# A change to a kernel

A Trainium2 kernel in raw Bass. Each change is traced through the code before it is run; then its result is given, and at the end why.

## The inputs

From the reference program:

~~~python
D_MODEL = 1024
BATCH = 1
SEQ = 2048
DEPTH = 2
N_A_LAYERS = DEPTH // 2
N_B_LAYERS = DEPTH - N_A_LAYERS
A_HEADS = 8
A_DK = 128
A_DV = 128
A_QK = A_HEADS * A_DK
A_V = A_HEADS * A_DV
A_CONV = 4
A_CONV_CH = 2 * A_QK + A_V
A_CHUNK = 64
A_IN = 2 * A_QK + 2 * A_V + 2 * A_HEADS
B_HEADS = 16
B_DH = 64
B_W = B_HEADS * B_DH
B_BLOCK = 128
B_IN = 2 * B_W
KV_IN = 2 * B_W + B_HEADS
NORM_EPS = 1e-6
kernel_name = "yoco_gdn_fox_sandwich_adaln"
_drawn_inputs = setup_inputs
def setup_inputs(seed: int = 0) -> dict:
    key = jax.random.key(seed)
    ks = iter(jax.random.split(key, 40))
    D = D_MODEL
    na, nb = N_A_LAYERS, N_B_LAYERS
    def nrm(shape, scale):
        return scale * jax.random.normal(next(ks), shape, jnp.float32)
    x = nrm((BATCH, SEQ, D), 1.0)
    c = nrm((BATCH, D), 1.0)
    a_mod_w = nrm((na, D, 3 * D), 0.5 * D ** -0.5)
    a_mod_b = nrm((na, 3 * D), 0.02)
    a_pre_g = 1.0 + nrm((na, D), 0.05)
    a_post_g = 1.0 + nrm((na, D), 0.05)
    a_w_in = nrm((na, D, A_IN), D ** -0.5)
    a_conv_w = nrm((na, A_CONV, A_CONV_CH), A_CONV ** -0.5)
    a_a_log = jnp.log(jax.random.uniform(next(ks), (na, A_HEADS), jnp.float32, 1.0, 16.0))
    dt = jnp.exp(jax.random.uniform(next(ks), (na, A_HEADS), jnp.float32, math.log(1e-3), math.log(0.1)))
    a_dt_bias = dt + jnp.log(-jnp.expm1(-dt))
    a_o_gain = 1.0 + nrm((na, A_DV), 0.05)
    a_w_out = nrm((na, A_V, D), A_V ** -0.5)
    kv_mod_w = nrm((D, 2 * D), 0.5 * D ** -0.5)
    kv_mod_b = nrm((2 * D,), 0.02)
    kv_norm_g = 1.0 + nrm((D,), 0.05)
    kv_w = jnp.concatenate([nrm((D, 2 * B_W), D ** -0.5), nrm((D, B_HEADS), 0.1 * D ** -0.5)], axis=1)
    kv_b_f = jax.random.uniform(next(ks), (B_HEADS,), jnp.float32, 1.0, 6.0)
    b_mod_w = nrm((nb, D, 3 * D), 0.5 * D ** -0.5)
    b_mod_b = nrm((nb, 3 * D), 0.02)
    b_pre_g = 1.0 + nrm((nb, D), 0.05)
    b_post_g = 1.0 + nrm((nb, D), 0.05)
    b_w_in = nrm((nb, D, B_IN), D ** -0.5)
    b_w_out = nrm((nb, B_W, D), B_W ** -0.5)
    return {"x": x, "c": c,
            "a_mod_w": a_mod_w, "a_mod_b": a_mod_b, "a_pre_g": a_pre_g, "a_post_g": a_post_g,
            "a_w_in": a_w_in, "a_conv_w": a_conv_w, "a_a_log": a_a_log, "a_dt_bias": a_dt_bias,
            "a_o_gain": a_o_gain, "a_w_out": a_w_out,
            "kv_mod_w": kv_mod_w, "kv_mod_b": kv_mod_b, "kv_norm_g": kv_norm_g, "kv_w": kv_w,
            "kv_b_f": kv_b_f,
            "b_mod_w": b_mod_w, "b_mod_b": b_mod_b, "b_pre_g": b_pre_g, "b_post_g": b_post_g,
            "b_w_in": b_w_in, "b_w_out": b_w_out}
def setup_inputs(seed=0):
    import zlib
    import numpy as np
    out = dict(_drawn_inputs(seed))
    spreads = {}
    factors = {'a_post_g': 3.306,
     'a_o_gain': 3.317,
     'kv_mod_b': 3.79,
     'kv_norm_g': 4.288,
     'b_mod_b': 2.873,
     'b_pre_g': 3.5,
     'b_post_g': 3.694}
    for name, (base, spread) in spreads.items():
        noise = np.random.default_rng([zlib.crc32(name.encode()), seed]).standard_normal(out[name].shape)
        drawn = base * np.exp(spread * noise) if base else spread * noise
        out[name] = __import__('jax').numpy.asarray(drawn.astype(out[name].dtype))
    for name, factor in factors.items():
        out[name] = (out[name] * factor).astype(out[name].dtype)
    return out
~~~

## The kernel

This version passes the check below. Parts that the changes do not touch are left out, as marked.

~~~python
from contextlib import ExitStack
from math import log
import concourse.bass as bass
from concourse import mybir
F32 = mybir.dt.float32
F32R = mybir.dt.float32r
BF16 = mybir.dt.bfloat16
U8 = mybir.dt.uint8
ALU = mybir.AluOpType
ACT = mybir.ActivationFunctionType
AX = mybir.AxisListType
P = 128
D = 1024
KC = D // P
SEQ = 2048
BLK = 512
NB = SEQ // BLK
NT = SEQ // P
AH = 8
BH = 16
DH = 64
# ... lines 22 to 33 left out
    def sb(self, name, shape, dt=F32):
        return self.ctx.enter_context(self.nc.sbuf_tensor(f"{self.name}_{name}", shape, dt))
    def ps(self, name, shape, dt=F32):
        return self.ctx.enter_context(self.nc.psum_tensor(f"{self.name}_{name}", shape, dt))
    def sem(self, name):
        self.sems.append(self.nc.alloc_semaphore(f"{self.name}_{name}"))
        return self.sems[-1]
# ... lines 41 to 46 left out
        self.eng, self.sem, self.base, self.n = eng, sem, 0, 0
# ... lines 48 to 52 left out
    def wait(self):
        self.eng.wait_ge(self.sem, self.base + self.n)
# ... lines 55 to 59 left out
def begin(nc, c, weights, s_mod, x, s_xnT):
    pieces = [(w, b, j) for w, b in weights for j in range(w.shape[1] // D)]
    assert NT == 2 * len(pieces)
    QW, QS = D // 4, P // 4
    with Stage(nc, "st") as st:
        ccol, csil = st.sb("ccol", [P, KC]), st.sb("csil", [P, KC])
        w_sb = st.sb("w", [P, 3, KC, D])
# ... lines 67 to 69 left out
        w_in = [st.sem(f"w_in{s}") for s in range(3)]
        b_in, row_stored = ([st.pool_sem(f"{n}{s}") for s in range(2)] for n in ("b_in", "row_stored"))
        ident, eps = st.sb("ident", [P, P]), st.sb("eps", [P, 1])
        xt = st.sb("x", [P, 4, D])
        xn, outT = st.sb("xn", [P, 2, D]), st.sb("outT", [P, 2, D])
        junk = st.sb("junk", [P, D])
# ... lines 76 to 83 left out
        def _(sp):
# ... lines 85 to 91 left out
            for n, (w, b, j) in enumerate(pieces):
                if n >= 3:
                    sp.wait_ge(summed, 2 * (n - 2))
                sp.dma_start(w_sb[:, n % 3], w[:, j * D:(j + 1) * D].rearrange("(k p) f -> p k f", p=P))\
                  .then_inc(w_in[n % 3], 16)
# ... lines 97 to 100 left out
        def _(pool):
            pool.memset(eps[:, :], EPS).then_inc(eps_ok, 1)
            make_identity(pool, ident[:, :], ident_ok)
            for i in range(NT + 2):
                n, first = i // 2, i % 2 == 0
                if first:
                    if n >= 1:
                        pool.wait_ge(added, 4 * n)
                        pool.dma_start(s_mod[0, (n - 1) * D:n * D].rearrange("(q f) -> q f", f=QW), row[0:P:QS, (n - 1) % 2])\
                            .then_inc(row_stored[(n - 1) % 2], 16)
                    if n < len(pieces):
                        b, j = pieces[n][1:]
                        pool.dma_start(bias[0:P:QS, n % 2], b[j * D:(j + 1) * D].rearrange("(q f) -> q f", f=QW))\
# ... lines 114 to 122 left out
        def _(act):
# ... lines 124 to 127 left out
            for i in range(NT):
# ... lines 129 to 133 left out
                nc.scalar.activation(ss[:, i:i + 1], ss[:, i:i + 1], ACT.Ln, bias=eps[:, :], scale=1.0 / D)\
# ... lines 135 to 161 left out
        def _(pe):
            pe.wait_ge(ident_ok, 2)
            pe.wait_ge(c_ready, 1)
            for i in range(NT):
# ... lines 166 to 173 left out
                if half == 0:
                    pe.wait_ge(w_in[n % 3], 16 * (n // 3 + 1))
# ... lines 176 to 182 left out
class Modulated:
    def __init__(self, st, s_xnT, s_mod, gain, shift_at, scale_at, scratch):
        self.st, self.nc = st, st.nc
# ... lines 186 to 195 left out
    def load_columns(self, sp):
        sp.dma_start(self.cols[:, 0], self.gain).then_inc(self.cols_in, 16)
        for n, at in ((1, self.scale_at), (2, self.shift_at)):
            sp.dma_start(self.cols[:, n], self.mod[0, at:at + D].rearrange("(k p) -> p k", p=P),
                         allow_slow_non_contiguous=True).then_inc(self.cols_in, 16)
    def load(self, sp, parts):
        for m in parts:
            n, k = m // KC, m % KC
            if m >= self.n_slots:
                sp.wait_ge(self.made, m - self.n_slots + 1)
            sp.dma_start(self.slots[m % self.n_slots], self.src[k * P:(k + 1) * P, n * BLK:(n + 1) * BLK])\
              .then_inc(self.x_in[m % self.n_slots], 16)
# ... lines 208 to 210 left out
    def scale(self, act):
        a = self.nc.scalar
        act.wait_ge(self.cols_ok, 2)
        for m in range(NB * KC):
# ... lines 215 to 218 left out
            if m % 2 == 0:
                act.wait_ge(self.scaled, m + 1)
                a.activation(high, x, ACT.Copy).then_inc(self.rounded[0], 1)
# ... lines 222 to 227 left out
    def make(self, dve, parts):
        v = self.nc.vector
        for m in parts:
# ... lines 231 to 235 left out
            v.tensor_tensor(low, x, high.bitcast(F32), ALU.subtract).then_inc(self.made, 1)
def three_passes(nc, out, w_high, w_low, h_high, h_low):
    for k in range(KC):
        nc.tensor.matmul(out, w_high[:, k], h_high[:, k], start=k == 0, stop=False)
        nc.tensor.matmul(out, w_high[:, k], h_low[:, k], start=False, stop=False)
        ins = nc.tensor.matmul(out, w_low[:, k], h_high[:, k], start=False, stop=k == KC - 1)
    return ins
def deltanet_projection(nc, s_xnT, s_mod, a_pre_g, a_w_in, a_conv_w, s_qkv, s_zT, s_abT):
    TPI = 4
# ... lines 245 to 247 left out
    with Stage(nc, "pa") as st:
# ... lines 249 to 252 left out
        h = Modulated(st, s_xnT, s_mod, a_pre_g, 0, D, [x[:, n * BLK:(n + 1) * BLK] for x in (sq, sil) for n in range(NB)])
        wraw = st.sb("wraw", [P, KC, TPI * P])
        w_high = st.sb("w_high", [P, 2, KC, P], F32R)
        w_low = st.sb("w_low", [P, 2, KC, P], F32R)
# ... lines 257 to 262 left out
        taps_in, w_in, ab_in = st.sem("taps_in"), st.sem("w_in"), st.sem("ab_in")
        consts_set = st.sem("consts_set")
        w_split, bank_full, bank_free = st.sem("w_split"), st.sem("bank_full"), st.sem("bank_free")
# ... lines 266 to 269 left out
        def weights(i):
            return a_w_in[:, bass.ds(i * (TPI * P), TPI * P)].rearrange("(k p) f -> p k f", p=P)
        @block.sync
        def _(sp):
            h.load_columns(sp)
            h.load(sp, range(KC))
            sp.dma_start(wraw[:, :, :], weights(0)).then_inc(w_in, 16)
            h.load(sp, range(KC, NB * KC))
            sp.dma_start(taps[:, :, :], a_conv_w).then_inc(taps_in, 16)
            sp.dma_start(wab[:, :, :], a_w_in[:, 4 * D:4 * D + 2 * AH].rearrange("(k p) f -> p k f", p=P))\
              .then_inc(ab_in, 16)
            with sp.Fori(1, ITERS) as i:
                sp.wait_ge(w_split, i * TPI)
                sp.dma_start(wraw[:, :, :], weights(i)).then_inc(w_in, 16)
        def tensor_tile(pe, T, slot, norm_before):
            pe.wait_ge(w_split, T + 1)
            for n in range(NB):
                pe.wait_ge(h.made, (n + 1) * KC)
                pe.wait_ge(bank_free, T * NB + (n + 1))
                three_passes(nc, y[:, n], w_high[:, slot], w_low[:, slot], h.high[:, :, n * BLK:(n + 1) * BLK],
# ... lines 290 to 303 left out
        def split(dve, slot, raw, steps):
            steps.did(nc.vector.tensor_copy(w_high[:, slot, :, 0:raw.shape[2]], raw))
            steps.wait()
            nc.vector.tensor_tensor(w_low[:, slot, :, 0:raw.shape[2]], raw,
                                    w_high[:, slot, :, 0:raw.shape[2]].bitcast(F32), ALU.subtract).then_inc(w_split, 1)
        def vector_tile(dve, i, T, t, norm_before, convolve, steps):
            dve.wait_ge(bank_full, T * NB + NB)
            if t == 0:
                dve.wait_ge(w_in, (i + 1) * 16)
            if t == 2:
                dve.wait_ge(w_in, (i + 2) * 16)
            at = (t + 2) % TPI * P
            split(dve, t % 2, wraw[:, :, at:at + P], steps)
            post(dve, T, t % 2, norm_before, convolve, steps)
        def post(dve, T, slot, norm_before, convolve, steps):
# ... lines 319 to 321 left out
            if convolve:
                dve.wait_ge(bank_free, T * NB + 2 * NB)
                dve.wait_ge(silu_done, T + 1)
                for j in range(4):
                    x = ybuf[:, slot, j:j + SEQ]
                    w = taps[:, bass.ds(T, 1), j:j + 1].rearrange("p a b -> p (a b)")
# ... lines 328 to 334 left out
        def _(dve):
# ... lines 336 to 339 left out
            for s, credit in ((bank_free, NB), (convolved, 2), (silu_done, 1)):
                dve.sem_inc(s, credit)
# ... lines 342 to 345 left out
            dve.wait_ge(w_in, 16)
            for T in range(2):
                split(dve, T, wraw[:, :, T * P:(T + 1) * P], steps)
# ... lines 349 to 360 left out
            for T in range(QK_ITERS * TPI, ITERS * TPI):
# ... lines 362 to 365 left out
                elif t == 2:
                    dve.wait_ge(bank_full, T * NB + NB)
                    dve.wait_ge(ab_in, 16)
                    steps.did(nc.vector.memset(w_high[:, 0].bitcast(F32), 0.0))
                    steps.did(nc.vector.memset(w_low[:, 0].bitcast(F32), 0.0))
                    steps.wait()
                    split(dve, 0, wab[:, :, :], steps)
        def scalar_tile(act, T, slot, norm_before, kind, steps):
# ... lines 374 to 377 left out
            for n in range(NB):
                act.wait_ge(bank_full, T * NB + (n + 1))
                out, f, rows = {"z": (sil[:, n * BLK:(n + 1) * BLK], ACT.Silu, P),
                                "ab": (acc[0:2 * AH, n * BLK:(n + 1) * BLK], ACT.Copy, 2 * AH)}\
                    .get(kind, (ybuf[:, slot, 3 + n * BLK:3 + (n + 1) * BLK], ACT.Copy, P))
# ... lines 383 to 413 left out
        def _(pool):
            with pool.Fori(0, QK_ITERS * TPI) as T:
                pool.wait_ge(scaled, T + 1)
                pool.dma_start(s_qkv[bass.ds(T * P, P), :], sil[:, :]).then_inc(stored, 16)
# ... lines 418 to 430 left out
class Event:
    def __init__(self, st, name, per=2, credit=0):
        self.sem, self.per, self.credit = st.sem(name), per, credit
    def wait(self, eng, rnd, part, back=0):
        value = rnd * self.per + (part + 1 + self.credit - back * self.per)
        assert not isinstance(value, int) or value > 0
        eng.wait_ge(self.sem, value)
    def done(self, ins):
        return ins.then_inc(self.sem, 1)
    def give_credit(self, eng):
        if self.credit:
            eng.sem_inc(self.sem, self.credit)
def over_heads(mask, n):
    return mask.unsqueeze(1).to_broadcast([P, n, P])
def delta_rule(nc, s_qkv, s_zT, s_abT, a_log, dt_bias, o_gain, level_masks, s_g, s_uT):
# ... lines 446 to 451 left out
    with Stage(nc, "dr") as st:
# ... lines 453 to 469 left out
        R, VN, S, ON, U = (st.sb(n, [P, AH, C]) for n in ("R", "VN", "S", "ON", "U"))
# ... lines 471 to 477 left out
        dve_passed, pool_passed = st.sem("dve_passed"), st.sem("pool_passed")
# ... lines 479 to 491 left out
        def group(g):
            return slice(g * HG, (g + 1) * HG)
# ... lines 494 to 499 left out
        def load(sp, c, s):
            tok = bass.ds(c * C, C)
            sp.dma_start(gb[s][:, :, :], s_g[:, tok].unsqueeze(0).to_broadcast([P, AH, C])).then_inc(gb_in[s], 16)
            sp.dma_start(qkv[s][:, :, :], s_qkv[P:, tok].rearrange("(t p) s -> p t s", p=P)).then_inc(qkv_in[s], 16)
            sp.dma_start(z[s][:, :, :], s_zT[:, tok].rearrange("(t p) s -> p t s", p=P)).then_inc(z_in[s], 16)
        def store(sp, c):
            for g in range(2):
                out_ok.wait(sp, c, g)
                sp.dma_start(s_uT[g * HG * P:(g + 1) * HG * P, bass.ds(c * C, C)].rearrange("(h p) s -> p h s", p=P),
                             U[:, group(g)]).then_inc(stored[g], 16)
        @block.sync
        def _(sp):
# ... lines 512 to 521 left out
            for s in range(2):
                load(sp, s, s)
            for g in range(2):
                sp.sem_inc(stored[g], 16)
            with sp.Fori(0, NC // 2 - 1) as i:
                for s in range(2):
                    store(sp, i * 2 + s)
                    load(sp, i * 2 + (s + 2), s)
# ... lines 530 to 534 left out
        def _(pool):
# ... lines 536 to 555 left out
            with pool.Fori(0, NC) as c:
                for q in range(2):
                    tr_ok.wait(pool, c, q, back=1)
                    pool.sem_inc(pool_passed, 1)
# ... lines 560 to 563 left out
        def gates_vector(dve):
# ... lines 565 to 578 left out
            steps.did(v.scalar_tensor_tensor(btmp[:, :], braw[:, :], 0.0, btmp[:, :], ALU.min, ALU.subtract))
# ... lines 580 to 587 left out
            steps.did(v.tensor_tensor(cols[:, EKG], psX[:, 1, 0:NC * AH].rearrange("p (c h) -> p c h", h=AH), cols[:, G_], ALU.subtract))
            steps.did(v.tensor_copy(cols[:, EGL], psX[:, 1, 0:NC * AH].rearrange("p (c h) -> p c h", h=AH)))
            steps.wait()
            dve.sem_inc(tables, 1)
# ... lines 592 to 594 left out
            dve.sem_inc(tables, 1)
# ... lines 596 to 704 left out
        def arguments(dve, c, s, which):
            stt = nc.vector.scalar_tensor_tensor
            for h in which:
                stt(arg_a[:, h], gb[s][:, h], sd[s][:, GB_, h:h + 1], mask_a[:, :], ALU.subtract, ALU.add)
                ins = stt(arg_p[:, h], gb[s][:, h], sd[s][:, G_, h:h + 1], mask_p[:, :], ALU.subtract, ALU.add)
                if h % HG == HG - 1:
                    args.done(ins)
        def scalars(dve, c, s):
            scal_d.done(nc.vector.tensor_copy(sd[s][:, :, :], cols[:, :, bass.ds(c, 1)].rearrange("p k a h -> p k (a h)")))
# ... lines 714 to 720 left out
        def vector_chunk(dve, c, i, s, first, more):
# ... lines 722 to 729 left out
            for g in range(2):
# ... lines 731 to 735 left out
                dve.sem_inc(dve_passed, 1)
# ... lines 737 to 741 left out
            for l in range(1, LV):
                for g in range(2):
                    tt_ok.wait(dve, c, 2 * (l - 1) + g)
                    dve.sem_inc(dve_passed, 1)
                    level_ok.done(v.copy_predicated(TT[:, group(g)], over_heads(levels[:, 1, l], HG),
                                                    psTT[:, g].rearrange("p (h c) -> p h c", h=HG)))
                    if l < LV - 1:
                        t_ok.wait(dve, c, 2 * (l - 1) + g)
                        dve.sem_inc(dve_passed, 1)
# ... lines 751 to 790 left out
        def scalar_chunk(act, c, i, s, first, more):
            a = nc.scalar
            on_ok.wait(act, c, 1, back=1)
            scal_a.done(a.activation(sa[:, :, :], cols[:, :, bass.ds(c, 1)].rearrange("p k a h -> p k (a h)"), ACT.Copy))
            for l in range(1, LV):
                for g in range(2):
                    z_ok.wait(act, c, 2 * l + g)
                    z_copied.done(a.activation(flat(Z, g), psZ[:, g], ACT.Copy))
                if l in (2, 3):
# ... lines 800 to 802 left out
                    for h in heads(g):
                        ins = a.activation(k_hat[:, h], at(psX, g, h), ACT.Copy, scale=sa[:, EKG, h:h + 1])
# ... lines 805 to 807 left out
            for g in range(2):
                tr_ok.wait(act, c, g)
                vn_ok.done(a.activation(flat(VN, g), psZ[:, g], ACT.Copy))
            for g in range(2):
# ... lines 812 to 820 left out
                for h in heads(g):
                    ins = a.activation(ON[:, h], at(psT, g, h), ACT.Copy, scale=rstd[:, h:h + 1])
# ... lines 823 to 836 left out
        def _(dve):
            gates_vector(dve)
            dve.wait_ge(consts_in, 48)
            for n, x in enumerate((B, Z)):
                nc.vector.tensor_copy(levels[:, n], x[:, 0:LV]).then_inc(levels_set, 1)
            dve.wait_ge(levels_set, 2)
            scalars(dve, 0, 0)
            dve.wait_ge(gb_in[0], 16)
            arguments(dve, 0, 0, range(AH))
            over_chunks(dve, vector_chunk)
        @block.scalar
        def _(act):
            gates_scalar(act)
            act.wait_ge(gb_in[0], 16)
            for g in range(2):
# ... lines 852 to 861 stand in the diff
        xt, xo, xn, xT = (st.sb(n, [P, 2, D]) for n in ("xt", "xo", "xn", "xT"))
# ... lines 863 to 869 stand in the diff
        sp_passed, w_rounded = st.sem("sp_passed"), st.sem("w_rounded")
        ev = lambda n, per=1, credit=0: Event(st, n, per, credit)
        u_split, y_ok, r_ok, out_ok = ev("u_split"), ev("y_ok", credit=2), ev("r_ok"), ev("out_ok", credit=2)
        r2_ok, xn_ok, turned_ok, xT_ok = ev("r2_ok"), ev("xn_ok"), ev("turned_ok", credit=2), ev("xT_ok", credit=2)
        block = st.block()
        def loop(eng, first, body):
            with eng.Fori(0, NT // 2 - 1) as i:
                for s in range(2):
                    body(i * 2 + s, i, s, False)
            for c in range(NT - 2, NT):
                body(c, c // 2, c % 2, True)
        @block.gpsimd
        def _(pool):
            make_identity(pool, ident[:, :], ident_ok)
            nc.gpsimd.memset(eps[:, :], EPS).then_inc(ident_ok, 1)
            pool.dma_start(gate[:, :], s_mod[:, gate_at:gate_at + D].to_broadcast([P, D])).then_inc(rows_in, 16)
            pool.dma_start(post[:, :], post_g.to_broadcast([P, D])).then_inc(rows_in, 16)
            def load(c, s):
                pool.dma_start(u[:, s], s_uT.rearrange("(k p) t -> p k t", p=P)[:, :, bass.ds(c * P, P)]).then_inc(u_in[s], 16)
                pool.dma_start(xt[:, s], x[bass.ds(c * P, P), :]).then_inc(x_in[s], 16)
            for s in range(2):
                load(s, s)
            with pool.Fori(0, NT // 2 - 1) as i:
                for s in range(2):
                    out_ok.wait(pool, i * 2 + s, 0)
                    load(i * 2 + (s + 2), s)
# ... lines 896 to 904 stand in the diff
            def store(c, i, s, last):
                out_ok.wait(sp, c, 0)
                sp.sem_inc(sp_passed, 1)
                sp.dma_start(x_out[bass.ds(c * P, P), :], xo[:, s]).then_inc(x_stored[s], 16)
                if s_xnT is not None:
                    xT_ok.wait(sp, c, 0)
                    sp.sem_inc(sp_passed, 1)
                    sp.dma_start(s_xnT.rearrange("(k p) t -> p k t", p=P)[:, :, bass.ds(c * P, P)],
                                 xT[:, s].rearrange("p (k t) -> p k t", k=KC)).then_inc(t_stored[s], 16)
            loop(sp, 0, store)
            for s in range(2):
                sp.wait_ge(x_stored[s], 16 * (NT // 2 + 1))
                if s_xnT is not None:
                    sp.wait_ge(t_stored[s], 16 * (NT // 2 + 1))
        def project(pe, c, s):
            u_split.wait(pe, c, 0)
            out_ok.wait(pe, c, 0, back=2)
            for k in range(KC):
                for w, x in ((u_high, w_high), (u_high, w_low), (u_low, w_high)):
                    for half in range(2):
                        at = slice(half * BLK, (half + 1) * BLK)
                        ins = nc.tensor.matmul(y[:, s, at], w[:, s, k], x[:, k, at], start=k == 0 and w is u_high and x is w_high,
# ... lines 927 to 929 left out
        def _(pe):
            pe.wait_ge(w_split, KC)
# ... lines 932 to 940 left out
                        ins = nc.tensor.transpose(turned[:, s, k * P:(k + 1) * P], xn[:, s, k * P:(k + 1) * P], ident[:, :])
                    turned_ok.done(ins)
            loop(pe, 0, body)
        @block.vector
        def _(dve):
            v = nc.vector
            steps = Steps(dve, step)
            for e in (y_ok, out_ok, turned_ok, xT_ok):
                e.give_credit(dve)
            def split(c, i, s):
                dve.wait_ge(u_in[s], i * 16 + 16)
                steps.did(v.tensor_copy(u_high[:, s], u[:, s]))
                steps.wait()
                u_split.done(v.tensor_tensor(u_low[:, s], u[:, s], u_high[:, s].bitcast(F32), ALU.subtract))
            split(0, 0, 0)
# ... lines 956 to 962 stand in the diff
            PER = 3
            start = steps.n
            def body(c, i, s, last):
                steps.restart(c * PER + start)
                y_ok.wait(dve, c, 0)
                r_ok.wait(dve, c, 0)
                dve.wait_ge(x_stored[s], i * 16 + 16)
                steps.did(v.scalar_tensor_tensor(xo[:, s], y[:, s], ss[:, s], gate[:, :], ALU.mult, ALU.mult))
                dve.wait_ge(x_in[s], i * 16 + 16)
                steps.wait()
                out_ok.done(v.tensor_tensor(xo[:, s], xo[:, s], xt[:, s], ALU.add))
                if s_xnT is not None:
                    r2_ok.wait(dve, c, 0)
                    turned_ok.wait(dve, c, 0, back=2)
                    xn_ok.done(v.tensor_scalar(xn[:, s], xo[:, s], ss[:, 2 + s], None, ALU.mult))
                if not last:
                    y_ok.wait(dve, c, 0)
                    split(c + 2, i + 1, s)
                else:
                    dve.sem_inc(step, 1)
                    steps.n += 1
                if s_xnT is not None:
                    turned_ok.wait(dve, c, 0)
                    dve.wait_ge(t_stored[s], i * 16 + 16)
                    xT_ok.done(v.tensor_copy(xT[:, s], turned[:, s]))
                assert steps.n == 2
            PER = 2
            loop(dve, 0, body)
        @block.scalar
# ... lines 992 to 999 stand in the diff
            per = 5 if s_xnT is not None else 2
            def root(src, col, event, c):
                steps.did(a.activation(junk[:, col // 2], src, ACT.Square, accum_out=ss[:, col]))
                steps.wait()
                steps.did(a.activation(ss[:, col], ss[:, col], ACT.Ln, bias=eps[:, :], scale=1.0 / D))
                steps.wait()
                event.done(a.activation(ss[:, col], ss[:, col], ACT.Exp, scale=-0.5))
            def body(c, i, s, last):
                per = 2 if s_xnT is None else 4
                steps.restart(c * per)
                y_ok.wait(act, c, 0)
                out_ok.wait(act, c, 0, back=2)
                root(y[:, s], s, r_ok, c)
                if s_xnT is not None:
                    out_ok.wait(act, c, 0)
# ... lines 1015 to 1017 left out
def plain_projection(nc, name, s_xnT, s_mod, gain, shift_at, scale_at, w, first_scale, s_split, second, s_second,
                     gates=None):
    TPI = 4
    ITERS = 2 * D // P // TPI
# ... lines 1022 to 1024 left out
    with Stage(nc, name) as st:
# ... lines 1026 to 1028 left out
        wraw = st.sb("wraw", [P, KC, TPI * P])
        w_high, w_low = st.sb("w_high", [P, 2, KC, P], F32R), st.sb("w_low", [P, 2, KC, P], F32R)
# ... lines 1031 to 1034 left out
        w_in, g_in = st.pool_sem("w_in"), st.pool_sem("g_in")
        ident_ok, w_split = st.sem("ident_ok"), st.sem("w_split")
# ... lines 1037 to 1041 left out
        def weights(i):
            return w[:, bass.ds(i * (TPI * P), TPI * P)].rearrange("(k p) f -> p k f", p=P)
        @block.gpsimd
        def _(pool):
            make_identity(pool, ident[:, :], ident_ok)
            pool.dma_start(wraw[:, :, :], weights(0)).then_inc(w_in, 16)
            if gates:
                pool.dma_start(wg[:, :, :], w[:, 2 * D:2 * D + BH].rearrange("(k p) f -> p k f", p=P)).then_inc(g_in, 16)
                pool.dma_start(bias[:, :], gates[0]).then_inc(g_in, 16)
            with pool.Fori(1, ITERS) as i:
                pool.wait_ge(w_split, i * TPI)
                pool.dma_start(wraw[:, :, :], weights(i)).then_inc(w_in, 16)
        @block.sync
        def _(sp):
            sp.sem_inc(p_stored, 64)
            for s in range(2):
                sp.sem_inc(stored[s], 16)
            h.load_columns(sp)
            h.load(sp, range(NB * KC))
            for T in range(HALF):
                sp.wait_ge(parts_ok, T + 3)
                for a in range(2):
                    for low in range(2):
                        at = (2 * T + a) * P + (1 - low) * DH
                        sp.dma_start(s_split[at:at + DH, :], parts[a * DH:(a + 1) * DH, low].bitcast(F32)).then_inc(p_stored, 16)
# ... lines 1067 to 1082 left out
        def tensor_tile(pe, T, slot):
            pe.wait_ge(w_split, T + 1)
            for n in range(NB):
                pe.wait_ge(h.made, (n + 1) * KC)
                pe.wait_ge(bank_free, T * NB + (n + 1))
                three_passes(nc, y[:, n], w_high[:, slot], w_low[:, slot], h.high[:, :, n * BLK:(n + 1) * BLK],
# ... lines 1089 to 1107 left out
        def split(dve, slot, raw, steps):
            steps.did(nc.vector.tensor_copy(w_high[:, slot, :, 0:raw.shape[2]], raw))
            steps.wait()
            nc.vector.tensor_tensor(w_low[:, slot, :, 0:raw.shape[2]], raw,
                                    w_high[:, slot, :, 0:raw.shape[2]].bitcast(F32), ALU.subtract).then_inc(w_split, 1)
        def split_next(dve, i, T, t, steps):
            dve.wait_ge(bank_full, T * NB + NB)
            dve.wait_ge(w_in, i * 16 + (32 if t >= 2 else 16))
            at = (t + 2) % TPI * P
            split(dve, t % 2, wraw[:, :, at:at + P], steps)
# ... lines 1118 to 1124 left out
        def _(dve):
            v = nc.vector
            dve.sem_inc(bank_free, NB)
            dve.sem_inc(parts_ok, 2)
# ... lines 1129 to 1131 left out
            dve.wait_ge(w_in, 16)
            for T in range(2):
                split(dve, T, wraw[:, :, T * P:(T + 1) * P], steps)
# ... lines 1135 to 1137 left out
            with dve.Fori(0, ITERS // 2) as i:
                steps.restart(i * PER_ITER + start)
                for t in range(TPI):
# ... lines 1141 to 1146 left out
                    v.tensor_tensor(parts[:, 1], obuf[:, t % 2], parts[:, 0].bitcast(F32), ALU.subtract).then_inc(parts_ok, 1)
                assert steps.n == PER_ITER
            steps.restart(ITERS // 2 * PER_ITER + start)
            for T in range(HALF, TILES):
                if T < TILES - 2:
                    split_next(dve, T // TPI, T, T % TPI, steps)
                elif gates and T == TILES - 2:
                    dve.wait_ge(bank_full, T * NB + NB)
                    dve.wait_ge(g_in, 32)
                    steps.did(v.memset(w_high[:, 0].bitcast(F32), 0.0))
                    steps.did(v.memset(w_low[:, 0].bitcast(F32), 0.0))
# ... lines 1158 to 1163 left out
            if gates:
# ... lines 1165 to 1172 left out
                steps.did(v.tensor_tensor(e, e, x, ALU.subtract))
# ... lines 1174 to 1180 left out
                v.tensor_tensor(parts[0:BH, 1], x, parts[0:BH, 0].bitcast(F32), ALU.subtract).then_inc(parts_ok, 1)
        @block.scalar
        def _(act):
# ... lines 1184 to 1191 left out
            with act.Fori(0, HALF // 2) as i:
                for t in range(2):
                    act.wait_ge(parts_ok, i * 2 + (t + 1))
                    evacuate(i * 2 + t, t, ACT.Copy, first_scale)
            for T in range(HALF, TILES):
# ... lines 1197 to 1202 left out
                evacuate(T, T % 2, ACT.Copy if by_token else ACT.Silu, 1.0)
            if gates:
                act.wait_ge(turned_ok, HALF - 1)
                act.wait_ge(g_in, 32)
                evacuate(TILES, 0, ACT.Identity, 1.0, BH, bias=bias[:, :])
                act.preload_act_table_set("natural_log_exp_and_others")
                act.wait_ge(abs_ok, 1)
                e = obuf[0:BH, 1]
                a.activation(e, e, ACT.Exp, scale=-1.0).then_inc(act_step, 1)
                act.wait_ge(act_step, 1)
                a.activation(e, e, ACT.Ln, bias=1.0).then_inc(act_step, 1)
def attention(nc, s_K, s_Fp, s_V, s_Q, s_ZT, s_u2T):
    PAIRS = BH // 2
    NQ = BLK // P
    MAIN = [(qb, kb) for qb in reversed(range(NB)) for kb in range(NQ * (qb + 1))]
    MAXI = [(qb, h, sub, grp) for qb in range(NB) for h in range(2) for sub in range(NQ) for grp in range(qb + 1)]
    STEPS, MAXS = len(MAIN), len(MAXI)
# ... lines 1220 to 1226 stand in the diff
        Z = [st.sb(f"Z{s}", [P, SEQ]) for s in range(2)]
        ident, ident_b, ones = st.sb("ident", [P, P]), st.sb("ident_b", [P, P], BF16), st.sb("ones", [P, DH])
        mask_q, mask_k = st.sb("mask_q", [P, P], BF16), st.sb("mask_k", [P, P], BF16)
        probs = st.sb("probs", [P, 3, 2, BLK])
        sum_v, sum_g = st.sb("sum_v", [P, 2, 2, BLK]), st.sb("sum_g", [P, 2, BLK])
        partial = st.sb("partial", [P, 2, NT, NB])
        top = st.sb("top", [P, 2 * NT])
        minus_top = st.sb("minus_top", [2 * NT, P], F32R)
        inv, u = st.sb("inv", [P, BLK]), st.sb("u", [P, 2, BLK])
        logits, rough = st.ps("logits", [P, 2, BLK]), st.ps("rough", [P, 2, BLK])
        o = st.ps("o", [P, 2, BLK])
        total, top_turned = st.ps("total", [P, BLK]), st.ps("top_turned", [P, BLK])
# ... lines 1239 to 1245 stand in the diff
        joined, total_ok = ev("joined", 2 * (NB - 1), 2), ev("total_ok", NB, 2)
        logged, inv_ok = ev("logged", NB), ev("inv_ok", NB)
        rough_ok, reduced = ev("rough_ok", MAXS), ev("reduced", MAXS, 2)
        top_ok, top_turned_ok, minus_ok = ev("top_ok", 1, 1), ev("top_turned_ok", 1), ev("minus_ok", 1, 1)
        gated, u_ok = ev("gated", NB, 2), ev("u_ok", NB, 1)
        block = st.block()
        ONE, TWO = 3 * 16, 5 * 16
        def over_pairs(eng, body):
            with eng.Fori(0, PAIRS // 2 - 1) as i:
                for s in range(2):
                    body(i * 2 + s, i, s, True)
            for p in range(PAIRS - 2, PAIRS):
                body(p, p // 2, p % 2, p < PAIRS - 1)
        def late(j, lag):
            return [m for m, end in enumerate(ENDS) if end + lag == j]
        def width_from(j):
            qb, kb = MAIN[j]
            return max(0, kb - qb * NQ) * P
        @block.gpsimd
        def _(pool):
            g = nc.gpsimd
            g.memset(ident[:, :], 0.0)
            g.memset(ident_b[:, :], 0.0)
            g.memset(mask_q[:, :], 0.0)
            g.memset(mask_k[:, :], 0.0)
            g.memset(ones[:, :], 1.0)
            g.memset(partial[:, :, :, :], -BIG).then_inc(consts, 1)
            pool.wait_ge(consts, 1)
            sel = lambda x, fill, op, step, mult: g.affine_select(
                out=x[:, :], in_=x[:, :], compare_op=op, fill=fill, base=0, pattern=[[step, P]], channel_multiplier=mult)
            sel(ident, 1.0, ALU.not_equal, -1, 1)
# ... lines 1277 to 1282 stand in the diff
                pool.sem_inc(u_stored[s], 16)
            def place(p, s):
                minus_ok.wait(pool, p, 0)
                pool.sem_inc(pool_passed, 1)
                for h in range(2):
                    pool.dma_start(Q1[s][DH + 2:DH + 3, h].bitcast(F32), minus_top[h * NT:(h + 1) * NT].bitcast(F32))\
                        .then_inc(top_in, 16)
            def body(p, i, s, more):
                for j in range(STEPS):
                    qb, kb = MAIN[j]
                    m = NB - 1 - qb
                    for h in range(2):
                        if (j, h) in ON_POOL:
                            at = ON_POOL.index((j, h))
                            off = width_from(j)
                            probs_ok.wait(pool, p, 2 * j + h)
                            x = probs[:, j % 3, h, off:BLK]
                            if kb == 1:
                                joined.wait(pool, p, 2 * m + h - 2)
                                pool.sem_inc(pool_passed, 1)
                                ins = g.tensor_copy(sum_g[:, h], x)
                            else:
                                g_summed.wait(pool, p, at - 2)
                                ins = g.tensor_tensor(sum_g[:, h, off:BLK], sum_g[:, h, off:BLK], x, ALU.add)
                            g_summed.done(ins)
                    if more and j == MAX_END + 3:
# ... lines 1309 to 1321 stand in the diff
                           (Z[s][:, at], s_ZT[bass.ds(p * P, P), at])):
# ... lines 1323 to 1339 stand in the diff
            for p in range(PAIRS - 2, PAIRS):
                store(p, p % 2, False)
# ... lines 1342 to 1348 stand in the diff
                pe.wait_ge(one_in[s][qb], i * ONE + ONE)
            width = BLK if grp < qb else (sub + 1) * P
            q_at = slice(qb * BLK + sub * P, qb * BLK + (sub + 1) * P)
            reduced.wait(pe, p, j - 2)
            ins = nc.tensor.matmul(rough[:, j % 2, 0:width], Q1[s][0:DH + 2, h, q_at],
                                   K1[s][0:DH + 2, h, grp * BLK:grp * BLK + width], start=True, stop=grp < qb)
            if grp == qb:
                ins = nc.tensor.matmul(rough[:, j % 2, sub * P:width], ident_b[:, :], mask_q[:, :], start=False, stop=True)
            rough_ok.done(ins)
        def reduce(dve, p, j):
            qb, h, sub, grp = MAXI[j]
            width = BLK if grp < qb else (sub + 1) * P
            if j == 0:
                top_ok.wait(dve, p, -1)
            rough_ok.wait(dve, p, j)
            reduced.done(nc.vector.tensor_reduce(partial[:, h, qb * NQ + sub, grp:grp + 1], rough[:, j % 2, 0:width],
                                                 AX.X, ALU.max))
            if j == MAXS - 1:
# ... lines 1367 to 1374 left out
        def negate_top(act, p):
            top_turned_ok.wait(act, p, 0)
            minus_ok.done(nc.scalar.activation(minus_top[:, :], top_turned[0:2 * NT, 0:P], ACT.Copy, scale=-1.0))
        def exact_logits(pe, p, j, h, s):
            qb, kb = MAIN[j]
            off = width_from(j)
            q_at, k_at = slice(qb * BLK + off, (qb + 1) * BLK), slice(kb * P, (kb + 1) * P)
            probs_ok.wait(pe, p, 2 * j + h - 2)
            out = logits[:, h, off:BLK]
            nc.tensor.matmul(out, K1[s][0:DH + 3, h, k_at], Q1[s][0:DH + 3, h, q_at], start=True, stop=False)
# ... lines 1385 to 1387 left out
        def sum_values(pe, p, j, s):
# ... lines 1389 to 1391 left out
            if kb == 0:
                gated.wait(pe, p, m - 2)
            probs_ok.wait(pe, p, 2 * j + 1)
            for h in range(2):
                at = slice(h * DH, (h + 1) * DH)
# ... lines 1397 to 1399 left out
        def sum_tiles(pe, p, m):
# ... lines 1401 to 1406 left out
            for h in range(2):
                ins = nc.tensor.matmul(total[h * DH:(h + 1) * DH], ones[:, :], sum_v[:, m % 2, h], start=True, stop=True)
            total_ok.done(ins)
        @block.tensor
        def _(pe):
            pe.wait_ge(consts, 2)
            for j in range(MAXS):
                rough_logits(pe, 0, 0, 0, j)
            turn_top(pe, 0)
            def body(p, i, s, more):
                for n in range(NB):
                    pe.wait_ge(two_in[s][n], i * TWO + TWO)
                pe.wait_ge(top_in, p * 32 + 32)
                for j in range(STEPS + 3):
                    if j < STEPS:
                        exact_logits(pe, p, j, 0, s)
                        exact_logits(pe, p, j, 1, s)
                        if more:
                            for r in max_steps(j):
                                rough_logits(pe, p + 1, i + s, 1 - s, r)
                    if 1 <= j <= STEPS:
                        sum_values(pe, p, j - 1, s)
                    for m in late(j, 3):
                        sum_tiles(pe, p, m)
                    if more and j == MAX_END + 1:
                        turn_top(pe, p + 1)
            over_pairs(pe, body)
# ... lines 1434 to 1442 stand in the diff
            def add_up(p, j, h):
                qb, kb = MAIN[j]
                m, off, at = NB - 1 - qb, width_from(j), ON_DVE.index((j, h))
                probs_ok.wait(dve, p, 2 * j + h)
                x, to = probs[:, j % 3, h, off:BLK], sum_v[:, m % 2, h, off:BLK]
                if kb == 0:
                    total_ok.wait(dve, p, m - 2)
                    ins = v.tensor_copy(to, x)
                else:
                    v_summed.wait(dve, p, at - 2)
                    ins = v.tensor_tensor(to, to, x, ALU.add)
                v_summed.done(ins)
            def join(p, m):
                for h in range(2):
                    g_summed.wait(dve, p, max(n for n, (j, hh) in enumerate(ON_POOL) if hh == h and MAIN[j][0] == NB - 1 - m))
                    v_summed.wait(dve, p, max(n for n, (j, hh) in enumerate(ON_DVE) if hh == h and MAIN[j][0] == NB - 1 - m))
                    joined.done(v.tensor_tensor(sum_v[:, m % 2, h], sum_v[:, m % 2, h], sum_g[:, h], ALU.add))
            def gate(p, i, s, m):
# ... lines 1461 to 1464 left out
                gated.done(v.tensor_tensor(u[:, m % 2], o[:, m % 2], Z[s][:, n * BLK:(n + 1) * BLK], ALU.mult))
            def normalize(p, m):
                inv_ok.wait(dve, p, m)
                gated.wait(dve, p, m)
                u_ok.done(v.tensor_tensor(u[:, m % 2], u[:, m % 2], inv[:, :], ALU.mult))
            def body(p, i, s, more):
                for j in range(STEPS + 5):
                    if more and j < STEPS:
                        for r in max_steps(j):
                            reduce(dve, p + 1, r)
                    if j < STEPS:
# ... lines 1476 to 1487 left out
        def _(act):
            act.preload_act_table_set("natural_log_exp_and_others")
            negate_top(act, 0)
            def summed(p, j, h):
                if (j % STEPS, h) in ON_POOL:
                    g_summed.wait(act, p, ON_POOL.index((j, h)))
                else:
                    v_summed.wait(act, p, ON_DVE.index((j % STEPS, h)) - (len(ON_DVE) if j < 0 else 0))
            def body(p, i, s, more):
                for j in range(STEPS + 4):
                    if j < STEPS:
# ... lines 1499 to 1510 left out
                    if more and j == MAX_END + 1:
# ... lines 1512 to 1517 left out
def build(nc, a, out):
    dram = lambda name, shape, dt=F32: nc.dram_tensor(name, shape, dt).ap()
    s_mod = dram("s_mod", (1, 8 * D))
    s_xnT = dram("s_xnT0", (D, SEQ))
    s_qkv = dram("s_qkv", (3 * D + P, SEQ))
    s_zT = dram("s_zT", (D, SEQ))
# ... lines 1524 to 1527 left out
    s_g, s_uT = dram("s_g", (AH, SEQ)), dram("s_uT", (D, SEQ))
    delta_rule(nc, s_qkv, s_zT, s_abT, a["a_log_col"], a["dt_bias_col"], a["o_gain_col"], a["level_masks"], s_g, s_uT)
    s_x1, s_xnT1 = dram("s_x1", (SEQ, D)), dram("s_xnT", (D, SEQ))
    output_projection(nc, "oa", s_uT, a["a_w_out"][0], s_mod, 2 * D, a["a_post_g"], a["x"][0], s_x1, s_xnT1)
    s_K, s_V, s_F = dram("s_K", (BH * P, SEQ)), dram("s_V", (SEQ, D)), dram("s_Fp", (BH, 2, SEQ))
    plain_projection(nc, "pk", s_xnT1, s_mod, a["kv_norm_cols"], 3 * D, 4 * D, a["kv_w"], 1.0, s_K, "by token", s_V,
                     (a["kv_b_f_col"], s_F))
    s_Q, s_ZT = dram("s_Q", (BH * P, SEQ)), dram("s_ZT", (D, SEQ))
    plain_projection(nc, "pb", s_xnT1, s_mod, a["b_pre_cols"], 5 * D, 6 * D, a["b_w_in"][0], DH ** -0.5, s_Q, "silu", s_ZT)
    s_u2T = dram("s_u2T", (D, SEQ))
    nc.disable_value_cache = True
    attention(nc, s_K, s_F, s_V, s_Q, s_ZT, s_u2T)
    nc.disable_value_cache = False
    output_projection(nc, "ob", s_u2T, a["b_w_out"][0], s_mod, 7 * D, a["b_post_g"], s_x1, out[0], None)
def kernel(**inputs):
# ... lines 1543 to 1554 left out
    for name, of in (("c_cols", "c"), ("a_pre_cols", "a_pre_g"), ("kv_norm_cols", "kv_norm_g"), ("b_pre_cols", "b_pre_g")):
        give(name, np.asarray(inputs[of]).reshape(KC, P).T)
    for name, of in (("a_log_col", "a_a_log"), ("dt_bias_col", "a_dt_bias"), ("o_gain_col", "a_o_gain"), ("kv_b_f_col", "kv_b_f")):
        give(name, np.asarray(inputs[of]).reshape(-1, 1))
# ... lines 1559 to 1561 left out
    out = nc.dram_tensor("out_0_dram", (1, SEQ, D), F32, kind="ExternalOutput").ap()
# ... lines 1563 to 1565 left out
~~~

## The check

Each version is built for the chip and then run in the instruction-level simulator with its race detector on. The run must end, and the outputs must be finite and agree with the reference within bounds. A version can fail by a data race, a semaphore race, a deadlock, NaN or inf, wrong values, a read of memory that it has not written, or a refusal by the build. The simulator fills memory that was never written with NaN and refuses most reads of bytes that still belong to an earlier tile.

## Change 1, to the kernel above

~~~diff
--- before.py
+++ after.py
@@ -852,10 +852,11 @@
                 exponentials(act, 0, 0, g)
             over_chunks(act, scalar_chunk)
 def output_projection(nc, name, s_uT, w_out, s_mod, gate_at, post_g, x, x_out, s_xnT):
+    WS = 4
     with Stage(nc, name) as st:
         ident, eps = st.sb("ident", [P, P]), st.sb("eps", [P, 1])
         w_high, w_low = st.sb("w_high", [P, KC, D], F32R), st.sb("w_low", [P, KC, D], F32R)
-        wraw = st.sb("wraw", [P, 2, D])
+        wraw = st.sb("wraw", [P, WS, D])
         gate, post = st.sb("gate", [P, D]), st.sb("post", [P, D])
         u = st.sb("u", [P, 2, KC, P])
         u_high, u_low = st.sb("u_high", [P, 2, KC, P], F32R), st.sb("u_low", [P, 2, KC, P], F32R)
@@ -863,7 +864,8 @@
         junk = st.sb("junk", [P, 2, D])
         ss = st.sb("ss", [P, 4, 1])
         y, turned = st.ps("y", [P, 2, D]), st.ps("turned", [P, 2, D])
-        w_in, x_stored, t_stored = ([st.sem(f"{n}{s}") for s in range(2)] for n in ("w_in", "x_stored", "t_stored"))
+        x_stored, t_stored = ([st.sem(f"{n}{s}") for s in range(2)] for n in ("x_stored", "t_stored"))
+        w_in = [st.sem(f"w_in{s}") for s in range(WS)]
         u_in, x_in = ([st.pool_sem(f"{n}{s}") for s in range(2)] for n in ("u_in", "x_in"))
         rows_in = st.pool_sem("rows_in")
         ident_ok, step, act_step, w_split = (st.sem(n) for n in ("ident_ok", "step", "act_step", "w_split"))
@@ -896,9 +898,9 @@
         @block.sync
         def _(sp):
             for k in range(KC):
-                if k >= 2:
-                    sp.wait_ge(w_split, k - 1)
-                sp.dma_start(wraw[:, k % 2], w_out[k * P:(k + 1) * P, :]).then_inc(w_in[k % 2], 16)
+                if k >= WS:
+                    sp.wait_ge(w_split, k - WS + 1)
+                sp.dma_start(wraw[:, k % WS], w_out[k * P:(k + 1) * P, :]).then_inc(w_in[k % WS], 16)
             for s in range(2):
                 sp.sem_inc(x_stored[s], 16)
                 sp.sem_inc(t_stored[s], 16)
@@ -956,7 +958,7 @@
             split(1, 0, 1)
             for k in range(KC):
                 dve.wait_ge(w_rounded, k + 1)
-                v.tensor_tensor(w_low[:, k], wraw[:, k % 2], w_high[:, k].bitcast(F32), ALU.subtract).then_inc(w_split, 1)
+                v.tensor_tensor(w_low[:, k], wraw[:, k % WS], w_high[:, k].bitcast(F32), ALU.subtract).then_inc(w_split, 1)
             dve.wait_ge(rows_in, 32)
             steps.did(v.tensor_tensor(gate[:, :], gate[:, :], post[:, :], ALU.mult))
             steps.wait()
@@ -992,8 +994,8 @@
         def _(act):
             a = nc.scalar
             for k in range(KC):
-                act.wait_ge(w_in[k % 2], 16 * (k // 2 + 1))
-                a.activation(w_high[:, k], wraw[:, k % 2], ACT.Copy).then_inc(w_rounded, 1)
+                act.wait_ge(w_in[k % WS], 16 * (k // WS + 1))
+                a.activation(w_high[:, k], wraw[:, k % WS], ACT.Copy).then_inc(w_rounded, 1)
             act.wait_ge(ident_ok, 3)
             act.preload_act_table_set("natural_log_exp_and_others")
             steps = Steps(act, act_step)
@@ -1220,7 +1222,7 @@
     ENDS = [j for j in range(STEPS) if j == STEPS - 1 or MAIN[j][0] != MAIN[j + 1][0]]
     ON_POOL = [(j, h) for j in range(STEPS) for h in range(2) if MAIN[j][0] and MAIN[j][1] % 2]
     ON_DVE = [(j, h) for j in range(STEPS) for h in range(2) if (j, h) not in ON_POOL]
-    MAX_END = STEPS - 6
+    MAX_START, MAX_END = 2, STEPS - 6
     with Stage(nc, "at") as st:
         K1, Q1, K2, Q2 = ([st.sb(f"{n}{s}", [P, 2, SEQ], F32R) for s in range(2)] for n in ("K1", "Q1", "K2", "Q2"))
         V = [st.sb(f"V{s}", [P, NT, P]) for s in range(2)]
@@ -1239,7 +1241,8 @@
         one_in, two_in = ([[st.sem(f"{n}{s}{b}") for b in range(NB)] for s in range(2)] for n in ("one_in", "two_in"))
         u_stored = [st.sem(f"u_stored{s}") for s in range(2)]
         top_in = st.pool_sem("top_in")
-        consts, rows_set, sp_passed, pool_passed = (st.sem(n) for n in ("consts", "rows_set", "sp_passed", "pool_passed"))
+        consts, sp_passed, pool_passed = (st.sem(n) for n in ("consts", "sp_passed", "pool_passed"))
+        rows_set = [st.sem(f"rows_set{s}") for s in range(2)]
         ev = lambda n, per, credit=0: Event(st, n, per, credit)
         logits_ok, probs_ok, pv_ok = ev("logits_ok", 2 * STEPS), ev("probs_ok", 2 * STEPS, 2), ev("pv_ok", STEPS, 3)
         v_summed, g_summed = ev("v_summed", len(ON_DVE), 6), ev("g_summed", len(ON_POOL))
@@ -1277,6 +1280,10 @@
             sel(ident_b, 1.0, ALU.not_equal, -1, 1)
             sel(mask_q, -BIG, ALU.is_ge, -1, 1)
             sel(mask_k, -BIG, ALU.is_ge, 1, -1).then_inc(consts, 1)
+            pool.wait_ge(consts, 2)
+            for x in (K1, Q1):
+                g.memset(x[1][DH:DH + 3].bitcast(F32), 1.0).then_inc(rows_set[1], 1)
+            pool.wait_ge(rows_set[1], 2)
             for e in (probs_ok, pv_ok, v_summed, joined, total_ok, reduced, top_ok, minus_ok, gated, u_ok):
                 e.give_credit(pool)
             for s in range(2):
@@ -1309,13 +1316,21 @@
                         place(p + 1, 1 - s)
             place(0, 0)
             over_pairs(pool, body)
-        def load(sp, p, s, n):
+        def sources(p, n):
+            return [x[bass.ds(p * (2 * P), 2 * P), n * BLK:(n + 1) * BLK].rearrange("(h w d) t -> w d h t", h=2, w=2)
+                    for x in (s_K, s_Q)]
+        def load_one(sp, p, s, n):
+            at = slice(n * BLK, (n + 1) * BLK)
+            for to, of in zip((K1, Q1), sources(p, n)):
+                sp.dma_start(to[s][0:DH, :, at].bitcast(F32), of[1]).then_inc(one_in[s][n], 16)
+        def load_gates(sp, p, s, n):
+            at = slice(n * BLK, (n + 1) * BLK)
+            sp.dma_start(K1[s][DH:DH + 2, :, at].bitcast(F32), s_Fp[bass.ds(p * 2, 2), :, at].rearrange("h w t -> w h t"))\
+              .then_inc(one_in[s][n], 16)
+        def load_two(sp, p, s, n):
             at = slice(n * BLK, (n + 1) * BLK)
             pair = bass.ds(p * (2 * P), 2 * P)
-            keys, queries = (x[pair, at].rearrange("(h w d) t -> w d h t", h=2, w=2) for x in (s_K, s_Q))
-            for to, of in ((K1[s][0:DH, :, at], keys[1]), (Q1[s][0:DH, :, at], queries[1]),
-                           (K1[s][DH:DH + 2, :, at], s_Fp[bass.ds(p * 2, 2), :, at].rearrange("h w t -> w h t"))):
-                sp.dma_start(to.bitcast(F32), of).then_inc(one_in[s][n], 16)
+            queries = sources(p, n)[1]
             for to, of in ((K2[s][:, :, at].bitcast(F32), s_K[pair, at].rearrange("(h p) t -> p h t", p=P)),
                            (Q2[s][0:DH, :, at].bitcast(F32), queries[1]), (Q2[s][DH:P, :, at].bitcast(F32), queries[0]),
                            (V[s][:, n * NQ:(n + 1) * NQ], s_V[at, bass.ds(p * P, P)].rearrange("(k t) d -> t k d", t=P)),
@@ -1323,17 +1338,24 @@
                 sp.dma_start(to, of).then_inc(two_in[s][n], 16)
         @block.sync
         def _(sp):
-            sp.wait_ge(rows_set, 4)
             for s in range(2):
                 for n in range(NB):
-                    load(sp, s, s, n)
+                    load_one(sp, s, s, n)
+                sp.wait_ge(rows_set[s], 2)
+                for n in range(NB):
+                    load_gates(sp, s, s, n)
+                for n in range(NB):
+                    load_two(sp, s, s, n)
             def store(p, s, load_next):
                 for m, n in enumerate(reversed(range(NB))):
+                    if load_next:
+                        gated.wait(sp, p, m)
+                        sp.sem_inc(sp_passed, 1)
+                        for part in (load_one, load_gates, load_two):
+                            part(sp, p + 2, s, n)
                     u_ok.wait(sp, p, m)
                     sp.sem_inc(sp_passed, 1)
                     sp.dma_start(s_u2T[bass.ds(p * P, P), n * BLK:(n + 1) * BLK], u[:, m % 2]).then_inc(u_stored[m % 2], 16)
-                    if load_next:
-                        load(sp, p + 2, s, n)
             with sp.Fori(0, PAIRS // 2 - 1) as i:
                 for s in range(2):
                     store(i * 2 + s, s, True)
@@ -1342,7 +1364,8 @@
             for s in range(2):
                 sp.wait_ge(u_stored[s], 16 * (PAIRS * NB // 2 + 1))
         def max_steps(j):
-            return range(j * MAXS // MAX_END, (j + 1) * MAXS // MAX_END) if j < MAX_END else ()
+            span = MAX_END - MAX_START
+            return range((j - MAX_START) * MAXS // span, (j + 1 - MAX_START) * MAXS // span) if MAX_START <= j < MAX_END else ()
         def rough_logits(pe, p, i, s, j):
             qb, h, sub, grp = MAXI[j]
             if j == 0 or qb != MAXI[j - 1][0]:
@@ -1434,9 +1457,8 @@
         @block.vector
         def _(dve):
             v = nc.vector
-            for s in range(2):
-                for x in (K1, Q1):
-                    v.memset(x[s][DH:DH + 3].bitcast(F32), 1.0).then_inc(rows_set, 1)
+            for x in (K1, Q1):
+                v.memset(x[0][DH:DH + 3].bitcast(F32), 1.0).then_inc(rows_set[0], 1)
             dve.wait_ge(consts, 2)
             for j in range(MAXS):
                 reduce(dve, 0, j)
~~~

### Trace

1. The hunks, in order.
 - `output_projection`: `WS = 4`; `wraw` goes from 2 to 4 slots.
 - `w_in` becomes 4 semaphores; `x_stored` and `t_stored` stay at 2 each.
 - SP's weight loop, DVE's `w_low` subtract and ACT's rounding use `k % WS`.
 - `attention`: `MAX_START = 2`; `rows_set` becomes a list of two.
 - Pool sets rows DH..DH+2 of `K1[1]`, `Q1[1]`, then gives its credits.
 - `load` is split into `load_one`, `load_gates`, `load_two` with helper `sources`.
 - SP's prologue waits per slot; `store` loads after `gated` and before `u_ok`.
 - `max_steps` spreads `MAXS` over steps 2 to `MAX_END`-1.
 - DVE's memsets cover slot 0 only.

2. Space for `wraw`. It grows by 8 KiB per partition. In KiB: `w_high` 32, `w_low` 32, `wraw` 16, `gate` and `post` 8, the three `u` buffers 24, `xt`/`xo`/`xn`/`xT` 32, `junk` 8, `ident` 0.5: about 152.5. The SBUF page of the Trainium skill gives about 208 KiB usable. There is ample room.

3. Weight ring. For k=0..3 SP issues without a wait into slots 0..3. k=4: `sp.wait_ge(w_split, 1)`, then it overwrites slot 0. k=7 waits for 4 and overwrites slot 3. Could slot 0 still be in use by ACT or DVE? `w_split` reaches 1 when DVE's subtract for k=0 completes, and that subtract waited for `w_rounded` 1, which ACT's copy posts on completion. Both readers are done.
 ACT at k=0 waits for `w_in[0]` ≥ 16, at k=4 for `w_in[0]` ≥ 32, at k=7 for `w_in[3]` ≥ 32. The second DMA on each semaphore starts only after ACT passed its first wait, so the two DMAs never share increments in flight. PE still waits for `w_split` = KC = 8. The two-name unpacking of `x_stored, t_stored` matches a two-item generator.

4. Row constants. DVE writes `K1[0][64:67]` and `Q1[0][64:67]`; Pool writes the same rows of slot 1. Each pair posts 2 to its own `rows_set[s]`, and SP waits for 2. GpSimd may write SBUF, the FP32 view of the buffer is the one DVE used, and the partition start is 64.
 Does `load_one`, issued before that wait, collide with the memset? It writes `[0:DH]`, partitions 0..63; the memset has 64..66. They are disjoint. `load_gates` writes 64..65 of `K1` and follows `sp.wait_ge(rows_set[s], 2)`, so ones cannot land over gates.
 Does PE see the ones before reading `Q1[s][0:DH + 2]`? It waits for `one_in[s][qb]` ≥ 48, which needs all three DMAs, and the third was issued after the row wait. Row 66 of `Q1` is later written by `place`, whose `minus_ok` follows the rough logits of that pair; for pair 0 these already passed the same wait.

5. Credits. Pool gives them after `pool.wait_ge(rows_set[1], 2)`, on increments from its own two memsets, so this cannot hang. Can a DVE increment replace a late credit? PE's first `reduced.wait(pe, 0, -2)` asks for 0+(-2+1+2) = 1; DVE's first `reduced` increment needs `rough_ok`, which comes after that PE wait. DVE's `top_ok.wait(dve, 0, -1)` asks for 1, again the credit. `gated` for SP at p=0, m=0 asks for 1+2 = 3: two credits and one gate, with no alternative set of increments.

6. Splitting `load`. `sources` returns the `s_K` and `s_Q` views in (w, d, h, t). `of[1]` gives the former `keys[1]` and `queries[1]`. In `load_two`, `sources(p, n)[1]` is the `s_Q` view, so `queries[1]` fills `Q2[0:DH]` and `queries[0]` fills `Q2[DH:P]` as before. The counts are 3 for `one_in` and 5 for `two_in`, matching `ONE` and `TWO`. The additional view of `s_K` made by `load_two` is unused and accesses nothing; the dynamic offset it computes costs some register arithmetic at most.

7. The earlier reload. After `gated.wait(sp, p, m)` SP overwrites block n = 3-m of slot s. Is every reader of that block done?
 - Keys and V, m=0, n=3: `MAIN` runs qb=3 first with kb 0..15. Blocks kb 12..15 appear only for qb=3; qb=2 stops at kb 11. For m=1, block 2 was used by qb=3 and qb=2, both finished. For m=3, block 0 was last used by qb=0.
 - Queries: block n is read only for qb=n.
 - Z: the printed gate multiplies `o[:, m % 2]` by `Z[s][:, n * BLK:...]` and posts `gated` on its own completion.
 - PE's reads: `sum_values` waits for `probs_ok`, and the probabilities come from logits that read K1/Q1/K2/Q2. The gate's own waits on `o` are left out, but reading a finished `o` requires the PV products, hence V and logits reads.
 - Rough logits for pair p in slot s ran during pair p-1 (or the prologue); PE then waited for `top_in` before its body p, so they are finished too.
 `u_ok` added only normalization by `inv`, which reads none of these buffers. The suspicion closes.

8. Does the reload hit row 66 or the constant rows? It covers `K1[0:66]`, `Q1[0:64]`, K2, Q2, V, Z. `Q1` row 66 is left for `place`; the ones in `Q1` rows 64..65 and `K1` row 66 persist.

9. Deadlock through SP. Its order per m is `gated` m, eight loads, `u_ok` m, store m. Gate m reuses `u[:, m % 2]` after store m-2, which lies earlier in SP's order. Gate (p+1, 0) needs store (p, 2), also before any wait for pair p+1. The loads wait for nothing else. No cycle appears. The last two pairs use `load_next` False and skip the extra wait.

10. `max_steps`. STEPS = 16+12+8+4 = 40, MAXS = 8·(1+2+3+4) = 80, MAX_END = 34, span = 32. j=0,1: empty. j=2: range(0, 2). j=3: range(2, 5). j=18: range(40, 42). j=33: range(77, 80). All 80 are covered once. PE and DVE call the same function, so they keep in step; `turn_top` at j=35 and `place` at j=37 still follow. Two or three tiles per step occurred before as well (80/34), and `rough` has two banks guarded by `reduced`.
 At j=2 of pair p, PE needs block 0 of pair p+1, loaded after `gated(p-1, 3)`. That gate belongs to DVE's body p-1, which precedes DVE's reduce for p+1. SP's preceding `u_ok(p-1, 2)` is in that body too. No circular wait.

11. Shared counts on `one_in`: pair p+2's DMAs add to `one_in[s][n]` only after `gated(p, m)`, long after PE passed its wait for pair p. The DMA page's warning about two in-flight DMAs sharing a semaphore is met, since each wait asks for the full sum of a round.

12. Weighing. The riskiest new access is the DMA into K/Q/V/Z block 3-m after `gated`; it closes with the descending qb order of `MAIN` and the gate's read of finished `o` and of `Z`. The ring of four closes on `w_split`, the rows on `rows_set[s]`. What remains is unseen gate waits and the builder's handling of additional dynamic offsets. The forecast is that the version passes.

Verdict before the run: it passes the check (chance of passing: 88 in 100).

### Result

The version passed the check.

## Why change 1 passed

A near version failed with a data race:

~~~text
RaceCondition: Serialization hazard (Pool instruction with Q7 core 0 writing SBUF partitions 64-79 then Pool instruction with Q7 core 4 writing SBUF partitions 64-79): the earlier instruction is Pool instruction #405 and engine Pool is only synchronized with Pool instructions through #403 when the current instruction issues; two Q7 cores both reading, or both writing, the same 16 SBUF partitions at the same time can corrupt data and hang the Pool engine (seen on trn2 hardware). Make the Pool engine wait for the earlier instruction's completion before it issues the current one.
Earlier instruction:
[cut]
~~~

From that version to this one:

~~~diff
--- before.py
+++ after.py
@@ -1284,4 +1284,5 @@
             for x in (K1, Q1):
                 g.memset(x[1][DH:DH + 3].bitcast(F32), 1.0).then_inc(rows_set[1], 1)
+            pool.wait_ge(rows_set[1], 2)
             for e in (probs_ok, pv_ok, v_summed, joined, total_ok, reduced, top_ok, minus_ok, gated, u_ok):
                 e.give_credit(pool)
~~~

The riskiest spot is Pool's new pair of memsets, `g.memset(x[1][DH:DH + 3].bitcast(F32), 1.0)`. Before the change the vector engine set these rows. Their operands start at partition 64, so Q7 core 0 writes partitions 64-79. A later Pool instruction that starts at partition 0 has core 4 write that range. The message states the rule: two cores must not both write the same 16 partitions at once. The GPSIMD page adds that consecutive Pool instructions are no barrier between cores.

`pool.wait_ge(rows_set[1], 2)` keeps this right: both memsets complete before Pool goes on. The near version differs by that line alone. Its message names instruction #405, with core 0 writing 64-79, unsynchronized when core 4 writes there. The pair is not named; #405 is likely one of the memsets, and the later one likely the first `g.tensor_copy(sum_g[:, h], x)`.

Other waits do not clearly replace the line: for pair 0, SP issues every slot 0 load before it waits on `rows_set[1]`, so Pool's waits on `minus_ok` and `probs_ok` need not follow the slot 1 memsets. On the other side, `pool.wait_ge(consts, 2)` separates the memsets from the selects that start at partition 0.

On a chip. No chip run of this version is shown, and a pass in the simulator leaves that open.

The trace in hindsight. The forecast rests on steps 3 to 11, which close the ring, the row constants, the early reload, the counts and the cycles. The gap is in steps 4 and 5: step 4 follows the memsets' bytes to SP and PE but not to the next Pool instruction, and step 5 reads `pool.wait_ge(rows_set[1], 2)` just as something that "cannot hang". The near run shows that this wait keeps Q7 cores 0 and 4 apart. Step 12 names the reload after `gated` as riskiest and omits this place. Step 7 rests partly on the gate's left-out waits; the pass settles that doubt for the simulator, along with the doubt over dynamic offsets.

To carry over. When an initialisation moves to Pool with an operand that starts at a partition other than 0, work out which Q7 core writes which 16 partitions, and check that Pool waits for its completion before an instruction with another start partition writes them.
